# A change to a kernel

A Trainium2 kernel in raw Bass. Each change is traced through the code before it is run; then its result is given, and at the end why.

## The inputs

From the reference program:

~~~python
D_MODEL = 2048
BATCH = 1
SEQ = 256
DEPTH = 1
DEC_BATCH = 8
DEC_SEQ = 4
PAST_LEN = 2048
PAGE_SIZE = 128
CONV_WIDTH = D_MODEL // 2
CONV_K = 3
POOL_WIDTH = D_MODEL // 2
POOL_WINDOWS = (2, 4, 8, 16)
N_POOL_GROUPS = 4
POOL_GROUP = POOL_WIDTH // N_POOL_GROUPS
POOL_STATE = 15
CHUNK = 128
GMLP_WIDTH = D_MODEL // 2
GMLP_HEAD = 128
GMLP_HEADS = GMLP_WIDTH // GMLP_HEAD
N_BRANCH = 3
IN_COLS = 3 * CONV_WIDTH + POOL_WIDTH + 2 * GMLP_WIDTH + N_BRANCH * D_MODEL
N_GROUPS_MOE = 4
EXP_PER_GROUP = 4
N_EXPERTS = N_GROUPS_MOE * EXP_PER_GROUP
TOP_K = 2
D_FF_EXPERT = D_MODEL // 4
EPS = 1e-6
kernel_name = 'hybrid_conv_pool_gmlp_hmoe_step'
_drawn_inputs = setup_inputs
def setup_inputs(seed: int = 0) -> dict:
    key = jax.random.key(seed)
    ks = jax.random.split(key, 32)
    f32 = jnp.float32
    def nrm(k, shape, scale=1.0):
        return jax.random.normal(k, shape, f32) * scale
    D = D_MODEL
    return {
        'x_prompt': nrm(ks[0], (BATCH, SEQ, D)),
        'x_sample': nrm(ks[1], (DEC_BATCH, DEC_SEQ, D)),
        'c_prompt': nrm(ks[2], (BATCH, D)),
        'c_sample': nrm(ks[3], (DEC_BATCH, D)),
        'state_conv': nrm(ks[4], (DEPTH, DEC_BATCH, CONV_K - 1, CONV_WIDTH)),
        'state_pool': nrm(ks[5], (DEPTH, DEC_BATCH, POOL_STATE, POOL_WIDTH)),
        'w_ada': nrm(ks[6], (DEPTH, D, 6 * D), 0.2 * D ** -0.5),
        'b_ada': nrm(ks[7], (DEPTH, 6 * D), 0.01),
        'g_norm1': 1.0 + nrm(ks[8], (DEPTH, D), 0.05),
        'w_in': nrm(ks[9], (DEPTH, D, IN_COLS), D ** -0.5),
        'conv_w': nrm(ks[10], (DEPTH, CONV_K, CONV_WIDTH), CONV_K ** -0.5),
        'pool_w': nrm(ks[11], (DEPTH, N_POOL_GROUPS, POOL_GROUP, POOL_GROUP), POOL_GROUP ** -0.5),
        'pool_scale': 1.0 + nrm(ks[12], (DEPTH, POOL_WIDTH), 0.1),
        'g_v': 1.0 + nrm(ks[13], (DEPTH, GMLP_WIDTH), 0.05),
        'w_s': nrm(ks[14], (DEPTH, GMLP_HEADS, CHUNK, CHUNK), CHUNK ** -0.5),
        'b_s': 1.0 + nrm(ks[15], (DEPTH, GMLP_HEADS, CHUNK), 0.1),
        'w_br': nrm(ks[16], (DEPTH, N_BRANCH, CONV_WIDTH, D), CONV_WIDTH ** -0.5),
        'w_o': nrm(ks[17], (DEPTH, D, D), D ** -0.5),
        'g_norm2': 1.0 + nrm(ks[18], (DEPTH, D), 0.05),
        'w_rg': nrm(ks[19], (DEPTH, D, N_GROUPS_MOE), D ** -0.5),
        'b_rg': nrm(ks[20], (DEPTH, N_GROUPS_MOE), 0.01),
        'w_re': nrm(ks[21], (DEPTH, D, N_EXPERTS), D ** -0.5),
        'b_re': nrm(ks[22], (DEPTH, N_EXPERTS), 0.01),
        'w_gate': nrm(ks[23], (DEPTH, N_EXPERTS, D, D_FF_EXPERT), D ** -0.5),
        'w_up': nrm(ks[24], (DEPTH, N_EXPERTS, D, D_FF_EXPERT), D ** -0.5),
        'w_down': nrm(ks[25], (DEPTH, N_EXPERTS, D_FF_EXPERT, D), D_FF_EXPERT ** -0.5),
        'g_final': 1.0 + nrm(ks[26], (D,), 0.05),
    }
def setup_inputs(seed=0):
    import zlib
    import numpy as np
    out = dict(_drawn_inputs(seed))
    spreads = {}
    factors = {'b_ada': 2.971,
     'pool_scale': 4.403,
     'b_s': 4.389,
     'g_norm2': 4.323,
     'b_rg': 8.0,
     'b_re': 8.0}
    for name, (base, spread) in spreads.items():
        noise = np.random.default_rng([zlib.crc32(name.encode()), seed]).standard_normal(out[name].shape)
        drawn = base * np.exp(spread * noise) if base else spread * noise
        out[name] = __import__('jax').numpy.asarray(drawn.astype(out[name].dtype))
    for name, factor in factors.items():
        out[name] = (out[name] * factor).astype(out[name].dtype)
    return out
~~~

## The kernel

This version passes the check below. Parts that the changes do not touch are left out, as marked.

~~~python
from contextlib import ExitStack
import concourse.bass as bass
from concourse import mybir
from concourse.bass import ds
F32 = mybir.dt.float32
F32R = mybir.dt.float32r
I32 = mybir.dt.int32
ALU = mybir.AluOpType
ACT = mybir.ActivationFunctionType
AX_X = mybir.AxisListType.X
P = 128
D = 2048
KT = D // P
TP = 256
NB, NL = 8, 4
TS = NB * NL
T = TP + TS
TT = [(0, P), (P, P), (TP, TS)]
NSEQ = 1 + NB
W = D // 2
WT = W // P
NPAR = 4
# ... lines 23 to 33 left out
KB = 1024
SQ_BEFORE = 5
ADA1_BLOCKS = 8
ADA_CHUNKS = 4
MIX_TILES = 48
MIX_RING = 6
# ... lines 40 to 66 left out
def build(nc, x_in, c_in, conv_in, pool_in, par_in, inv_in, w_ada, w_mix, w_gt, w_br, w_o, pool_w, w_s, b_s,
          w_r, b_r, w_gate, w_up, w_down, y_out, conv_out, pool_out, v_out):
    ctx = ExitStack()
    with ctx:
# ... lines 71 to 73 left out
        def size(shape):
            n = 4
            for s in shape[1:]:
                n *= s
            return n
        def region(off, end, *parts):
            out = []
            for name, shape, dt in parts:
                out.append(at(name, off, shape, dt))
                off += (size(shape) + 31) // 32 * 32
# ... lines 84 to 90 stand in the diff
        o_y = o_h + 2 * KT * T * 4
        o_p = o_y + 3 * KT * T * 4
        o_end = 229344 - base
        ring8 = [at(f"ring{k}", 8 * KB * k, [P, 4, 512]) for k in range(12)]
        mixw = [at(f"mixw{k}", 8 * KB * k, [P, KT, P]) for k in range(MIX_RING)]
        brw = at("brw", 24 * KB, [P, 3 * WT, P])
        adaw = [at(f"adaw{k}", (36 + 8 * k) * KB, [P, 4, 512]) for k in range(2)]
        dring = [at(f"dring{k}", 8 * KB * k, [P, D]) for k in range(12)]
        wst, = region(48 * KB, 52 * KB, ("wst", [P, WT, P], F32))
        merged, = region(o_m, o_s, ("merged", [P, KT, T], F32))
# ... lines 101 to 118 left out
        h2, = region(o_y + 2 * KT * T * 4, o_p, ("h2", [P, KT, T], F32))
# ... lines 120 to 127 left out
        lasting = (
            ("wr", [P, KT, 32], F32), ("mod", [P, 6 * KT, NSEQ], F32), ("par", [P, N_PAR], F32), ("ident", [P, P], F32),
# ... lines 130 to 133 left out
        wr, mod, par, ident, ones, tri, iota, sel, w4, br, valid, lg, mk, cb, rk, sc, rnd = region(o_p, o_end, *lasting)
        scaled, = region(o_p, o_p + size([P, KT, 32]), ("scaled", [P, 2, 2, TS], F32))
        o_q = o_p + sum((size(shape) + 31) // 32 * 32 for _, shape, _ in lasting)
# ... lines 137 to 142 left out
        pw, inv = region(o_q2, o_end, ("pw", [P, NPAR, 2, 2, P], F32), ("inv", [P, NPAR, 16], F32))
# ... lines 144 to 146 left out
        def rest_rows(t_, f0, n):
            if t_ < 2:
                return tlo[:, t_, f0:f0 + n]
            return tlo_a[0:TS, f0:f0 + n] if f0 < TLO_A else tlo_b[0:TS, f0 - TLO_A:f0 - TLO_A + n]
        print('FREE', o_end - o_q)
        bank = [ctx.enter_context(nc.psum_tensor(f"bank{k}", [P, 512], F32)) for k in range(8)]
# ... lines 153 to 156 left out
        slot_loaded = [sem(f"slot_loaded{k}") for k in range(12)]
# ... lines 158 to 168 left out
        logit_sums, logits_done, htr_done, rank_done = (sem(n) for n in ("logit_sums", "logits_done", "htr_done", "rank_done"))
# ... lines 170 to 175 left out
        yb_ready, vtok_a, sig_ready, mh_ready, thi_ready, exp_ready, lgp_ready = (
            sem(n) for n in ("yb_ready", "vtok_a", "sig_ready", "mh_ready", "thi_ready", "exp_ready", "lgp_ready"))
# ... lines 178 to 181 left out
        vn_ready, vtok_d, yc_ready, merged_ready, ml_ready, x1_ready, tlo_ready, sq15_ready = (
            sem(n) for n in ("vn_ready", "vtok_d", "yc_ready", "merged_ready", "ml_ready", "x1_ready", "tlo_ready", "sq15_ready"))
        exp_in, mk_ready, rounds_ready, oh_ready, gc_ready, xg_d, hid_ready, ye_d, acc_ready, round_ready, y_ready = (
            sem(n) for n in ("exp_in", "mk_ready", "rounds_ready", "oh_ready", "gc_ready", "xg_d", "hid_ready",
                             "ye_d", "acc_ready", "round_ready", "y_ready"))
        pch, consts, masked, ya_ready, d_ready, ybs_ready, ycs_ready, sqs_ready, hs_ready, tlp_ready, yp_ready = (
            sem(n) for n in ("pch", "consts", "masked", "ya_ready", "d_ready", "ybs_ready", "ycs_ready", "sqs_ready",
                             "hs_ready", "tlp_ready", "yp_ready"))
        def mix_unit(it, k):
            if k >= 2 * MIX_RING:
                it, k = it + 1, k - 2 * MIX_RING
            s, h = k // 2, k % 2
            return (mixw[s][:, HALF * h:HALF * (h + 1), :], mix_loaded[s], it * 16 + 16, it * (2 * MIX_RING) + k, k % NSPL)
# ... lines 195 to 208 left out
        def mix_then_gates(it, k):
            return mix_unit(it, k) if it < MIX_IT - 1 or k < 2 * MIX_RING else gate_unit(0, k - 2 * MIX_RING)
        def gates_then_wo(ot, k):
            return gate_unit(ot, k) if ot < KT - 1 or k < GATE_HALVES else wo_unit(0, k - GATE_HALVES)
        from_one = {"tensor": (ada_sel, tr_done, gath_done, st_done), "scalar": (part_ready, st_ready, ye_a), "vector": (mod_ready, merged_ready, hid_ready, acc_ready, ye_d)}
        def slot_uses(k):
            return 16 * (ADA1_BLOCKS // 2) if k < 8 else 0
        block = ctx.enter_context(nc.Block())
        @block.sync
        def _(sp):
            sp.dma_start(xa[:], x_in).then_inc(x_loaded, 16)
            sp.dma_start(cT[:], c_in).then_inc(c_loaded, 16)
            sp.dma_start(par[:], par_in).then_inc(par_loaded, 16)
# ... lines 222 to 235 stand in the diff
                sp.dma_start(mixw[k][:], w_mix[k]).then_inc(mix_loaded[k], 16)
            sp.wait_ge(ada_used, 32)
            sp.dma_start(wst[:], w_s).then_inc(mixpar_loaded, 16)
            sp.dma_start(bs[:], b_s.partition_broadcast(P)).then_inc(mixpar_loaded, 16)
            sp.dma_start(zzs[:], conv_in).then_inc(mixpar_loaded, 16)
            sp.wait_ge(h_ready, 4)
            sp.wait_ge(hp_ready, 4)
            sp.dma_start(pw[:], pool_w).then_inc(mixpar_loaded, 16)
            sp.dma_start(inv[:], inv_in).then_inc(mixpar_loaded, 16)
            sp.wait_ge(consts, 1)
# ... lines 246 to 248 left out
            with sp.Fori(1, MIX_IT) as it:
                for k in range(MIX_RING):
                    sp.wait_ge(lo_ready, it * 12 + (2 * k + 2 - 12))
                    sp.dma_start(mixw[k][:], w_mix[ds(it * MIX_RING + k, 1)].rearrange("a p k c -> p (a k) c"))\
                        .then_inc(mix_loaded[k], 16)
            def gate_load(ot, n, at_value):
                sp.wait_ge(lo_ready, at_value)
                sp.dma_start(mixw[n][:], w_gt[ds(ot * 3 + n, 1)].rearrange("a p k c -> p (a k) c"))\
                    .then_inc(mix_loaded[n], 16)
            def br_load(ot):
                sp.wait_ge(lo_ready, ot * GATE_HALVES + MIX_HALVES)
# ... lines 260 to 266 stand in the diff
            br_load(0)
            sp.wait_ge(mix_mm, WT)
            ada_load(0, 0)
            ada_load(0, 1)
            with sp.Fori(0, KT - 1) as ot:
                ada_load(ot, 2)
                ada_load(ot, 3)
                for n in range(3):
                    gate_load(ot + 1, n, ot * GATE_HALVES + (MIX_HALVES + 2 * n + 2))
                ada_load(ot + 1, 0)
                ada_load(ot + 1, 1)
                br_load(ot + 1)
            ada_load(KT - 1, 2)
            ada_load(KT - 1, 3)
            def wo_load(v, s):
                sp.wait_ge(lo_ready, v * 6 + (WO_BASE + 2 * s + 2 - 6))
                sp.dma_start(mixw[s][:], w_o[ds(v * 3 + s, 1)].rearrange("a p k c -> p (a k) c"))\
                    .then_inc(mix_loaded[s], 16)
            for s in range(3):
                sp.wait_ge(lo_ready, WO_BASE - GATE_HALVES + 2 * s + 2)
                sp.dma_start(mixw[s][:], w_o[s]).then_inc(mix_loaded[s], 16)
            def expert_load(n, c):
# ... lines 289 to 296 stand in the diff
            sp.wait_ge(lo_ready, WO_BASE)
            sp.wait_ge(ada_used, 32 + 4 * KT)
            for c in range(3):
                expert_load(0, c)
            sp.wait_ge(merged_ready, KT + 1)
            sp.dma_start(x1[:], x_in).then_inc(x1_loaded, 16)
            sp.wait_ge(ml_ready, 4)
            for c in (3, 4):
                expert_load(0, c)
            with sp.Fori(1, 5) as v:
# ... lines 307 to 325 left out
            for q in range(4):
                sp.wait_ge(y_ready, q + 1)
                sp.wait_ge(yp_ready, q + 1)
                sp.dma_start(y_out[:, 4 * q:4 * q + 4, :], h2[:, 4 * q:4 * q + 4, :]).then_inc(stores, 16)
# ... lines 330 to 335 left out
        def _(gp):
# ... lines 337 to 341 left out
            gp.memset(ident[:], 0.0)
# ... lines 343 to 346 left out
            select(ident[:], [[-1, P]], 0, 1, ALU.not_equal, 1.0)
# ... lines 348 to 363 left out
            for f in range(WT):
# ... lines 365 to 396 left out
                src, src_s, bufs = pp[:], ps_[:], [pa, pb_]
                for k in range(n):
# ... lines 399 to 401 left out
                    gp.tensor_tensor(dst[:, lo:NPP], src[:, lo:NPP], src[:, lo - s_:NPP - s_], ALU.add)
                    chain.link(gp.tensor_tensor(dst_s[:, :, lo:20], src_s[:, :, lo:20], src_s[:, :, lo - s_:20 - s_],
                                                ALU.add))
                    src, src_s = dst, dst_s
                mean, mean_s = bufs[n % 2][:, 0:NPP], bufs[n % 2][:, NPP:].rearrange("p (b l) -> p b l", l=20)
                gp.tensor_scalar(mean[:, 32:NPP], src[:, 32:NPP], 1.0 / (1 << n), 0.0, ALU.mult, ALU.add)
                gp.tensor_tensor(mean[:, 16:32], src[:, 16:32], inv[:, g, :], ALU.mult)
# ... lines 409 to 433 left out
            gp.wait_ge(ada_sel, ADA1_BLOCKS + KT + 1)
# ... lines 435 to 441 left out
            hs = h2[:, :, TP:T]
# ... lines 443 to 448 left out
            for k, u in enumerate(BY_GPSIMD):
                t_, q = UNITS[u]
                n = TT[t_][1]
                piece = ye[0:n, 512 * (k % 2):512 * (k % 2) + 512]
                gp.wait_ge(thi_ready, u + 1)
                gp.tensor_copy(thi[0:n, t_, 512 * q:512 * q + 512], piece).then_inc(tlp_ready, 1)
                gp.wait_ge(tlp_ready, 2 * k + 1)
                for f in (0, 256):
                    f0 = 512 * q + f
                    last = gp.tensor_tensor(rest_rows(t_, f0, 256), piece[:, f:f + 256],
                                            thi[0:n, t_, f0:f0 + 256].bitcast(F32), ALU.subtract)
                last.then_inc(tlp_ready, 1)
            gp.wait_ge(tlp_ready, 2 * len(BY_GPSIMD))
            gp.memset(ye[:], 0.0).then_inc(tlp_ready, 1)
# ... lines 463 to 465 left out
            for f in range(3, KT, 4):
                chain.link(gp.tensor_scalar(h2[:, f, :], x1[:, f, :], par[:, C_GF + f:C_GF + f + 1], 0.0, ALU.mult, ALU.add))
            gp.wait_ge(rs_ready, 2)
            for f in range(3, KT, 4):
                gp.tensor_tensor(h2[:, f, :], h2[:, f, :], v_rs[:], ALU.mult).then_inc(yp_ready, 1)
        @block.scalar
        def _(act):
# ... lines 473 to 476 left out
            def split_hi(unit):
                src, loaded, value, u, b = unit
                act.wait_ge(loaded, value)
                act.wait_ge(w_used, u + 1)
                act.activation(wh[:, b], src, ACT.Copy).then_inc(hi_ready, 1)
# ... lines 482 to 506 left out
            def mix_step(it, s, unit):
                split_hi(unit(it, 2 * s + 3))
                act.wait_ge(w_used, it * 12 + (2 * s + 2 + NSPL))
                act.activation(proj[:, ds(it * MIX_RING + s, 1), :].rearrange("p a t -> p (a t)"),
                               bank[s][:, 0:T], ACT.Copy).then_inc(tile_saved, 1)
                split_hi(unit(it, 2 * s + 4))
            with act.Fori(0, MIX_IT - 1) as it:
                for s in range(MIX_RING):
                    mix_step(it, s, mix_unit)
# ... lines 516 to 540 left out
            def gates_step(ot, unit):
# ... lines 542 to 547 left out
                save_part(ot + ADA1_BLOCKS)
# ... lines 549 to 558 left out
                    split_hi(wo_unit(v, k))
            for k in range(3, 8):
                split_hi(wo_unit(4, k))
            root(3)
            for f in range(KT):
                act.wait_ge(h_ready, 4 + f + 1)
                act.activation(h2[:, f, 0:TP], h2[:, f, 0:TP], ACT.Identity, bias=mod[:, SH2 + f, 0:1])\
                    .then_inc(hp_ready, 1)
            act.wait_ge(logit_sums, 1)
            act.activation(lgp[:], bank[1][:, 0:T], ACT.Copy).then_inc(lgp_ready, 1)
            def take(u):
                t_, q = UNITS[u]
                n = TT[t_][1]
                act.wait_ge(htr_done, u + 1)
                b = bank[2 + u % 6]
                if u not in BY_GPSIMD:
                    last = act.activation(thi[0:n, t_, 512 * q:512 * q + 512], b[0:n, :], ACT.Copy)
                else:
                    k = BY_GPSIMD.index(u)
                    if k >= 2:
# ... lines 579 to 589 stand in the diff
                    act.wait_ge(gath_done, i * 8 + (2 * q + 1) + 1)
                    act.activation(xg[:, 4 * q:4 * q + 2, :],
                                   bank[4].rearrange("p (a n) -> p a n", a=2) if q % 2 == 0 else
                                   bank[6].rearrange("p (a n) -> p a n", a=2), ACT.Copy).then_inc(xg_a, 1)
                for e in range(EPG):
                    m1 = i * EPG + (e + 1)
                    act.wait_ge(moe_used, m1 * 12 - 4)
                    act.wait_ge(tr_done, i * EPG + e + 1)
                    act.activation(gus[:], bank[0][:], ACT.Copy).then_inc(gu_saved, 1)
                    act.wait_ge(st_done, m1 + 1)
# ... lines 600 to 617 left out
        def _(dve):
# ... lines 619 to 622 left out
            def tt(out, a, b, op):
                return dve.tensor_tensor(out, a, b, op)
            def split_lo(unit):
                src, _, _, u, b = unit
                dve.wait_ge(hi_ready, u + 1)
                tt(wl[:, b], src, wh[:, b].bitcast(F32), ALU.subtract).then_inc(lo_ready, 1)
# ... lines 629 to 639 left out
            def save_mod(n, chunk):
                dve.wait_ge(ada_sel, n + 1 + 1)
                bias = par[:, ds(chunk, 4)].unsqueeze(2).broadcast_to([P, 4, NSEQ])
                tt(mod[:, ds(chunk, 4), :], bank[7][:, 0:4 * NSEQ].rearrange("p (c s) -> p c s", s=NSEQ), bias, ALU.add)\
# ... lines 644 to 648 left out
            def modulate(x, a, shift, q):
                sl = slice(4 * q, 4 * q + 4)
# ... lines 651 to 661 left out
            for q in range(4):
# ... lines 663 to 668 left out
                sl = slice(4 * q, 4 * q + 4)
# ... lines 670 to 672 left out
            with dve.Fori(0, MIX_IT - 1) as it:
                for k in range(3, 15):
                    split_lo(mix_unit(it, k))
# ... lines 676 to 699 left out
            def merged_rests(q):
                dve.wait_ge(mh_ready, q + 1)
                sl = slice(4 * q, 4 * q + 4)
                tt(ml[:, sl, :], merged[:, sl, :], mh[:, sl, :].bitcast(F32), ALU.subtract).then_inc(ml_ready, 1)
            def gates_step(ot, unit):
# ... lines 705 to 708 left out
                dst = merged[:, ds(ot, 1), :].rearrange("p a t -> p (a t)")
# ... lines 710 to 720 left out
                save_mod(ot + ADA1_BLOCKS, ot * 4 + 2 * KT)
# ... lines 722 to 730 left out
            def save_x1(v, s):
                o1 = ds(v * 3 + s, 1)
                gate1 = mod[:, ds(v * 3 + (GT1 + s), 1), :].rearrange("p a s -> p (a s)")
# ... lines 734 to 755 left out
            chain.link(tt(h2[:, :, TP:T].rearrange("p f (b l) -> p f b l", l=NL),
                          x1[:, :, TP:T].rearrange("p f (b l) -> p f b l", l=NL),
                          a2[:, :, 1:NSEQ].unsqueeze(3).broadcast_to([P, KT, NB, NL]), ALU.mult))
            dve.wait_ge(sums_done, 3)
            rsqrt(bank[2][:, 0:T], D, 3)
            dve.sem_inc(rs_ready, 1)
            for f in range(KT):
                dve.scalar_tensor_tensor(h2[:, f, 0:TP], x1[:, f, 0:TP], a2[:, f, 0:1], v_rs[:, 0:TP], ALU.mult,
                                         ALU.mult).then_inc(h_ready, 1)
            def rest(u):
                t_, q = UNITS[u]
                n = TT[t_][1]
                dve.wait_ge(thi_ready, u + 1)
                for f in (0, 256):
                    f0 = 512 * q + f
                    last = tt(rest_rows(t_, f0, 256), bank[2 + u % 6][0:n, f:f + 256],
                              thi[0:n, t_, f0:f0 + 256].bitcast(F32), ALU.subtract)
# ... lines 773 to 779 stand in the diff
            chain.link(last)
            def col(a, n=1):
                return sc[:, :, a:a + n]
            def wide(ap, n):
                return ap.broadcast_to([P, 3, n])
            def reduce(out, src, op):
                chain.link(dve.tensor_reduce(out, src, AX_X, op))
            def top_of(src, m, eq, one, w):
                reduce(col(m), src, ALU.max)
                chain.link(tt(col(eq, 4), src, wide(col(m), 4), ALU.is_equal))
# ... lines 790 to 794 left out
            chain.link(tt(col(26, 4), lg[:, :, 0:4], wide(col(G_MAX), 4), ALU.subtract))
            by_group = mk[:].rearrange("p t (g j) -> p t g j", g=NG)
            def spread(dst, four):
                dve_ = dst.rearrange("p t (g j) -> p t g j", g=NG)
                return tt(dve_, col(OHG, 4).unsqueeze(3).broadcast_to([P, 3, NG, EPG]),
                          four.unsqueeze(2).broadcast_to([P, 3, NG, EPG]), ALU.mult)
            chain.link(tt(by_group, lg[:, :, 4:20].rearrange("p t (g j) -> p t g j", g=NG),
                          col(OHG, 4).unsqueeze(3).broadcast_to([P, 3, NG, EPG]), ALU.mult))
            reduce(col(SEL, 4), by_group.rearrange("p t g j -> p t j g"), ALU.add)
            top_of(col(SEL, 4), M1, EQ, OH1, FIRST)
# ... lines 805 to 812 stand in the diff
            chain.link(tt(col(36), col(36), col(37), ALU.mult))
            chain.link(dve.reciprocal(col(36), col(36)))
            chain.link(tt(col(37), col(36), col(35), ALU.mult))
            chain.link(tt(col(EQ, 4), col(OH1, 4), wide(col(36), 4), ALU.mult))
            chain.link(tt(col(26, 4), col(OH2, 4), wide(col(37), 4), ALU.mult))
            chain.link(tt(col(EQ, 4), col(EQ, 4), col(26, 4), ALU.add))
            chain.link(tt(col(OH1, 4), col(OH1, 4), col(OH2, 4), ALU.add))
# ... lines 820 to 826 stand in the diff
                                                1.0, mk[:], ALU.add, ALU.mult))
            chain.link(dve.tensor_scalar(rk[:, :, 0:NE], rk[:, :, 0:NE], -1.0, None, ALU.add))
            dve.tensor_scalar(rk[:, :, NE:NE + EPG], rk[:, :, 0:EPG], -float(CAP), None, ALU.add)
            def one_hot(four):
                tt(oh[:].rearrange("p t (e c) -> p t e c", e=EPG),
                   iota[:].unsqueeze(1).unsqueeze(1).broadcast_to([P, 3, EPG, CAP]),
                   rk[:, :, four].unsqueeze(3).broadcast_to([P, 3, EPG, CAP]), ALU.is_equal).then_inc(oh_ready, 1)
            one_hot(slice(0, EPG))
            chain.link(dve.tensor_reduce(sc[:, 0, 8:8 + NE], bank[1][:, 64:64 + 3 * NE].rearrange(
                "p (t e) -> p e t", e=NE), AX_X, ALU.add))
            dve.tensor_scalar(sc[:, 0, 1:6], iota[:, 0:5], float(CAP), None, ALU.mult)
            chain.link(dve.tensor_reduce(sc[:, 0, 0:1], sc[:, 0, 8:8 + NE], AX_X, ALU.max))
# ... lines 839 to 845 stand in the diff
                b = 4 + 2 * (j % 2)
                for h in range(2):
                    last = tt(smp(scaled[:, j % 2, h, :]), smp(bank[b + h][:, TP:T]), seqs(mod[:, GT2 + 8 * h + j, :]), ALU.mult)
                last.then_inc(dch, 1)
                for h in range(2):
                    f = 8 * h + j
                    dve.scalar_tensor_tensor(x1[:, f, 0:TP], bank[b + h][:, 0:TP], mod[:, GT2 + f, 0:1], x1[:, f, 0:TP],
                                             ALU.mult, ALU.add)
                chain.after()
                tt(x1[:].rearrange("p (h j) t -> p h j t", h=2)[:, :, j, TP:T],
                   x1[:].rearrange("p (h j) t -> p h j t", h=2)[:, :, j, TP:T], scaled[:, j % 2], ALU.add).then_inc(acc_ready, 1)
            def experts(i, g):
                chain.loop(i, 8 * EPG)
                four = ds(g * EPG, EPG)
# ... lines 860 to 867 left out
                for e in range(EPG):
# ... lines 869 to 871 left out
                    if e == EPG - 1:
                        dve.wait_ge(gc_ready, i + 1)
                        one_hot(ds(g * EPG + EPG, EPG))
# ... lines 875 to 894 left out
            for q in range(4):
                for f in range(4 * q, 4 * q + 3):
                    last = dve.scalar_tensor_tensor(h2[:, f, :], x1[:, f, :], par[:, C_GF + f:C_GF + f + 1], v_rs[:],
# ... lines 898 to 900 left out
        def _(pe):
# ... lines 902 to 904 left out
            mm = pe.matmul
            def sums(src, n, b, q_of):
                for f in range(n):
# ... lines 908 to 910 left out
                    last = mm(bank[b][:, 0:T], ones[:], src[:, f, :], start=f == 0, stop=f == n - 1)
                last.then_inc(sums_done, 1)
            sums.quarter = 0
            def ada_chunk(buf, j, loaded, value):
                pe.wait_ge(loaded, value)
                for q in range(4):
                    last = mm(bank[6][32 * q:32 * q + 32, :], cT[:, 4 * j + q, :], buf[:, q, :], start=j == 0,
                              stop=j == ADA_CHUNKS - 1, tile_position=(0, 32 * q))
                last.then_inc(ada_used, 1)
            def ada_select(n):
                pe.wait_ge(part_ready, n + 1 + 1)
                pe.wait_ge(mod_ready, n + 1)
                for c in range(4):
                    last = mm(bank[7][:, NSEQ * c:NSEQ * c + NSEQ], part[:, P * c:P * c + P], sel[:, 0:NSEQ], start=True, stop=True)
# ... lines 925 to 928 left out
            with pe.Fori(0, ADA1_BLOCKS // 2) as it:
                for b in range(2):
                    n = it * 2 + b
                    pe.wait_ge(part_ready, n + 1)
                    for j in range(ADA_CHUNKS):
                        ada_chunk(ring8[4 * b + j], j, slot_loaded[4 * b + j], it * 16 + 16)
                    ada_select(n)
            def half(unit, b, hi, lo, first, start, stop):
                _, _, _, u, s = unit
                pe.wait_ge(lo_ready, u + 1)
                for k in range(HALF):
                    out = bank[b][:, 0:T]
                    mm(out, wh[:, s, k, :], hi[:, first + k, :], start=start and k == 0, stop=False)
                    mm(out, wh[:, s, k, :], lo[:, first + k, :], start=False, stop=False)
                    last = mm(out, wl[:, s, k, :], hi[:, first + k, :], start=False, stop=stop and k == HALF - 1)
                last.then_inc(w_used, 1)
            def tile(unit_of, it, k, b, hi, lo):
                half(unit_of(it, k), b, hi, lo, 0, True, False)
                half(unit_of(it, k + 1), b, hi, lo, HALF, False, True)
            def mix_tile(it, s):
                pe.wait_ge(tile_saved, it * MIX_RING + (s + 1))
                pe.wait_ge(hl_ready, 2)
                half(mix_unit(it, 2 * s), s, hh, hl, 0, True, False)
                pe.wait_ge(hl_ready, 4)
                half(mix_unit(it, 2 * s + 1), s, hh, hl, HALF, False, True)
            with pe.Fori(0, MIX_IT - 1) as it:
                for s in range(MIX_RING):
                    mix_tile(it, s)
            def vtr(u):
                tt, half_ = u // 2, u % 2
                c0, n = TT[tt]
                if tt >= 1:
                    pe.wait_ge(vtok_a if half_ == 0 else vtok_d, tt)
                for f in range(4):
                    last = mm(bank[6 + half_][0:n, P * f:P * f + P], proj[:, 4 * WT + 4 * half_ + f, c0:c0 + n],
                              ident[:], start=True, stop=True)
                last.then_inc(vtr_done, 1)
            for s in range(MIX_RING):
                mix_tile(MIX_IT - 1, s)
                if s == 0:
                    pe.wait_ge(masked, 1)
                    for f in range(WT):
# ... lines 971 to 974 left out
                        for k in range(2):
                            last = mm(bank[6 + f % 2][:, 0:T], pw[:, g, k, f % 2, :], proj[:, 4 * (2 * g + k) + 3, :],
# ... lines 977 to 988 left out
            for h in range(WT):
# ... lines 990 to 994 left out
                for c in range(2):
                    mm(b[:, P * c:P * c + P], vtok[:, c, P * h:P * h + P], wst[:, h, :], start=True, stop=True)
                mm(b[:, TP:T], vtok[0:TS, 2, P * h:P * h + P], bd[:, h, :], start=True, stop=True).then_inc(mix_mm, 1)
# ... lines 998 to 1003 left out
            def gates_step(ot):
                for n in range(3):
                    pe.wait_ge(sig_ready, ot * 3 + (n + 1))
                    tile(gate_unit, ot, 2 * n, n, hh, hl)
                    if n == 0:
                        pe.wait_ge(part_ready, ot + ADA1_BLOCKS + 1)
                        for j in range(2):
                            ada_chunk(adaw[j], j, ada_loaded[j], ot * 32 + 16)
                for j in range(2, 4):
                    ada_chunk(adaw[j % 2], j, ada_loaded[j % 2], ot * 32 + 32)
                pe.wait_ge(merged_ready, ot + 1)
                for n in range(3):
                    branch(ot, n)
                    if n == 1:
                        ada_select(ot + ADA1_BLOCKS)
# ... lines 1019 to 1027 left out
                    half(wo_unit(v, 2 * s + 1), s, mh, ml, HALF, False, True)
            pe.wait_ge(x1_ready, 16)
            tile(wo_unit, 5, 0, 0, mh, ml)
            pe.wait_ge(sqs_ready, 1)
            mm(bank[2][:, 0:T], ones[:], sqs[:], start=True, stop=False)
            pe.wait_ge(sq15_ready, 1)
            mm(bank[2][:, 0:T], ones[:], lgp[:], start=False, stop=True).then_inc(sums_done, 1)
            def logits(q):
                for c in range(4):
                    pe.wait_ge(hp_ready, 4 + 4 * q + c + 1)
                    last = mm(bank[1][32 * c:32 * c + 32, 0:T], wr[:, 4 * q + c, :], h2[:, 4 * q + c, :], start=q == 0,
                              stop=q == 3, tile_position=(0, 32 * c))
                if q == 3:
                    last.then_inc(logit_sums, 1)
            def turn(units):
                for u in units:
                    t_, q = UNITS[u]
                    c0, n = TT[t_]
                    if u >= 6:
                        pe.wait_ge(thi_ready, u - 5)
                        pe.wait_ge(tlo_ready, sum(k not in BY_GPSIMD for k in range(u - 5)))
                    for f in range(4):
                        last = mm(bank[2 + u % 6][0:n, P * f:P * f + P], h2[:, 4 * q + f, c0:c0 + n], ident[:],
# ... lines 1051 to 1068 stand in the diff
            mm(bank[1][:, NE:3 * NE].rearrange("p (t e) -> p t e", e=NE), ones[:],
# ... lines 1070 to 1075 stand in the diff
                for h in range(2):
                    rows = slice(64 * h, 64 * h + 64)
                    last = mm(bank[b + h][:, 0:T], ye[rows, P * j:P * j + P], sT[e_before % 2][rows, :], start=True,
                              stop=True, tile_position=(64 * h, 0))
                last.then_inc(scat_done, 1)
            def experts(i):
                pe.wait_ge(oh_ready, i + 1)
                pe.wait_ge(acc_ready, i * (8 * EPG) + 1)
                def gather(dp):
                    b = 4 + dp % 4
                    if dp >= 4:
                        pe.wait_ge(xg_d if dp % 2 else xg_a, i * 4 + (dp // 2 - 1))
                    for d in range(2):
                        f0 = P * (2 * dp + d)
                        for t_, (_, n) in enumerate(TT):
                            mm(bank[b][:, 256 * d:256 * d + 256], thi[0:n, t_, f0:f0 + P], oh[0:n, t_, :],
                               start=t_ == 0, stop=False)
                            last = mm(bank[b][:, 256 * d:256 * d + 256], rest_rows(t_, f0, P), oh[0:n, t_, :],
                                      start=False, stop=t_ == 2)
                    last.then_inc(gath_done, 1)
                for dp in range(4):
                    gather(dp)
                for e in range(EPG):
                    m = i * EPG + e
                    slots = slice(CAP * e, CAP * e + CAP)
                    pe.wait_ge(st_ready, m + 1)
                    if e == 0:
                        pe.wait_ge(gc_ready, i + 1)
                    for c in range(4):
                        pe.wait_ge(slot_loaded[(2 * c + 3) % 12], m * 16 + (16 + slot_uses((2 * c + 3) % 12)))
                        pe.wait_ge(slot_loaded[(2 * c + 4) % 12], m * 16 + (16 + slot_uses((2 * c + 4) % 12)))
                        gate, up = ring8[(2 * c + 3) % 12], ring8[(2 * c + 4) % 12]
                        if e == 0:
                            pe.wait_ge(xg_a, i * 4 + (c + 1))
                            pe.wait_ge(xg_d, i * 4 + (c + 1))
                        for k in range(4):
                            kt = 4 * c + k
                            a = mm(bank[0][0:CAP, :], xg[:, kt, slots], gate[:, k, :], start=kt == 0, stop=kt == KT - 1,
                                   tile_position=(0, 0))
                            b = mm(bank[0][CAP:2 * CAP, :], xg[:, kt, slots], up[:, k, :], start=kt == 0,
                                   stop=kt == KT - 1, tile_position=(0, CAP))
# ... lines 1117 to 1122 stand in the diff
                            if e == 0:
                                pe.wait_ge(xg_a, i * 4 + 4)
                                pe.wait_ge(xg_d, i * 4 + 4)
                            pe.wait_ge(ye_a, m + 1)
                            pe.wait_ge(ye_d, m + 1)
                        if c > 0:
                            scatter(c - 1, e + 1, m * 8)
                    for j in (3, 4, 5):
                        scatter(j, e + 1, m * 8)
                    pe.wait_ge(gu_saved, m + 1)
                    for t_, (c0, n) in enumerate(TT):
                        for h in range(2):
                            last = mm(bank[0][CAP * h:CAP * h + CAP, c0:c0 + n], gc[0:n, t_, e], ident[0:n, 0:n],
                                      start=True, stop=True, tile_position=(0, CAP * h))
                    last.then_inc(st_done, 1)
                    for f in range(FT):
                        last = mm(bank[1][:, P * f:P * f + P], gus[:, P * f:P * f + P], ident[:], start=True, stop=True)
                    last.then_inc(tr_done, 1)
                    for j in (6, 7):
                        scatter(j, e + 1, m * 8)
                    pe.wait_ge(hid_ready, m + 1 + 1)
                    for c in range(FT):
                        k = (c + 11) % 12
                        pe.wait_ge(slot_loaded[k], m * 16 + (16 + slot_uses(k)))
                        for b in range(2):
                            for h in range(2):
                                last = mm(bank[2 + b][CAP * h:CAP * h + CAP, :], hid[:, c, :],
# ... lines 1150 to 1158 stand in the diff
                with pe.Fori(0, NG) as g:
                    experts(r * NG + g)
            pe.wait_ge(ye_a, rounds * NE + 1)
            pe.wait_ge(ye_d, rounds * NE + 1)
            for j in range(11):
                if j < 8:
                    scatter(j, NE - 1, rounds * (8 * NE))
                if j >= 3:
                    pe.wait_ge(sqs_ready, j - 3 + 2)
                    last = mm(bank[0][:, 0:T], ones[:], sq4[:, j - 3, :], start=j == 3, stop=j == 10)
            last.then_inc(sums_done, 1)
def kernel(x_prompt, x_sample, c_prompt, c_sample, state_conv, state_pool, w_ada, b_ada, g_norm1, w_in,
           conv_w, pool_w, pool_scale, g_v, w_s, b_s, w_br, w_o, g_norm2, w_rg, b_rg, w_re, b_re,
           w_gate, w_up, w_down, g_final):
    import numpy as np
    import concourse.bacc as bacc
    from concourse.bass_utils import run_bass_kernel_spmd
    (x_prompt, x_sample, c_prompt, c_sample, state_conv, state_pool, w_ada, b_ada, g_norm1, w_in, conv_w, pool_w,
     pool_scale, g_v, w_s, b_s, w_br, w_o, g_norm2, w_rg, b_rg, w_re, b_re, w_gate, w_up, w_down, g_final) = (
        np.asarray(a) for a in (
            x_prompt, x_sample, c_prompt, c_sample, state_conv, state_pool, w_ada, b_ada, g_norm1, w_in, conv_w, pool_w,
# ... lines 1180 to 1185 stand in the diff
    pool = np.pad(tiles(state_pool[0].transpose(2, 0, 1)), ((0, 0), (0, 0), (0, 0), (1, NL))).swapaxes(0, 1)
    params = np.concatenate(
        [tiles(v[0]) for v in (b_ada, g_norm1, g_norm2)] + [tiles(g_final)] + [tiles(v[0]) for v in (g_v, pool_scale)]
        + [tiles(conv_w[0].T).reshape(P, -1)], axis=1)
    inv = np.array([[1.0 / min(t + 1, 2 << g) for t in range(16)] for g in range(NPAR)], np.float32)
    inv = np.broadcast_to(inv, (P, NPAR, 16))
    w_t = w_in[0].reshape(KT, P, -1, P).transpose(2, 1, 0, 3)
    bg, cg, hc, pl, u, v = (w_t[WT * k:WT * k + WT] for k in range(6))
    w_mix = np.concatenate([np.stack([cg, hc, bg, pl], axis=1).reshape(4 * WT, P, KT, P), v, u])
    w_gt = w_t[MIX_TILES:].reshape(3, KT, P, KT, P).swapaxes(0, 1).reshape(3 * KT, P, KT, P)
    w_brt = w_br[0].reshape(3 * WT, P, KT, P).transpose(2, 1, 0, 3)
# ... lines 1197 to 1206 stand in the diff
    nc = bacc.Bacc("TRN2", target_bir_lowering=False, num_devices=1)
    args = [nc.dram_tensor(k, a.shape, mybir.dt.from_np(a.dtype), kind="ExternalInput").ap() for k, a in arrays.items()]
    args += [nc.dram_tensor(f"out_{k}", s, F32, kind="ExternalOutput").ap() for k, s in outs.items()]
    build(nc, *args)
    got = run_bass_kernel_spmd(nc, [arrays], core_ids=[0]).results[0]
    y = got["out_y"].transpose(2, 1, 0).reshape(T, D)
    conv = got["out_conv_state"].transpose(2, 3, 1, 0).reshape(1 + NB, 2, W)
    pool = got["out_pool_state"].reshape(WT, P, 1 + NB, PST).transpose(2, 3, 0, 1).reshape(1 + NB, PST, W)
    v = got["out_v"].transpose(2, 1, 0).reshape(1, NB, NL, W)
    return (y[:TP].reshape(1, TP, D), y[TP:].reshape(NB, NL, D), conv[:1][None], pool[:1][None], conv[1:][None],
            pool[1:][None], v)
~~~

## The check

Each version is built for the chip and then run in the instruction-level simulator with its race detector on. The run must end, and the outputs must be finite and agree with the reference within bounds. A version can fail by a data race, a semaphore race, a deadlock, NaN or inf, wrong values, a read of memory that it has not written, or a refusal by the build. The simulator fills memory that was never written with NaN and refuses most reads of bytes that still belong to an earlier tile. The race detector takes semaphore waits and drains, with what follows from them, as order. Queue order serves between TensorE's matmuls and transposes, except in the row-tile case below; on another engine it does not order a compute instruction's write after an earlier compute instruction's read, whatever the distance. It also counts as data races, when nothing orders them, two engines on one PSUM bank and 32-partition quadrant, reads included; two matmuls from different row tiles of one tiling mode into one bank and quadrant; and two Pool instructions in which different Q7 cores both read or both write the same 16 partitions, the cores being counted from each operand's start partition. A wait on an engine's compute instruction covers its earlier compute instructions. Most reads of SBUF or PSUM bytes last written under another tensor's name are refused, padding included.

## Change 1, to the kernel above

~~~diff
--- before.py
+++ after.py
@@ -84,7 +84,7 @@
             assert off <= end, (parts[0][0], off, end)
             return out
         UNITS = [(t_, q) for q in range(4) for t_ in range(3)]
-        BY_GPSIMD = (1, 4, 7)
+        BY_GPSIMD = (0, 2, 4, 7)
         o_m = 52 * KB
         o_s = o_m + KT * T * 4
         o_h = o_s + 2 * NSPL * HALF * P * 4 + 2 * KB
@@ -222,14 +222,14 @@
             sp.dma_start(wr[:], w_r).then_inc(par_loaded, 16)
             sp.dma_start(br[:], b_r.partition_broadcast(P)).then_inc(par_loaded, 16)
             def ada_src(blk, j):
-                return w_ada.rearrange("(k p) n -> p k n", p=P)[:, 4 * j:4 * j + 4, blk]
+                return w_ada[blk, j:j + 1].rearrange("a b p k n -> p (a b k) n")
             for k in range(8):
-                sp.dma_start(ring8[k][:], ada_src(slice(KT * P * (k // 4), KT * P * (k // 4) + 512), k % 4))\
+                sp.dma_start(ring8[k][:], ada_src(slice(4 * (k // 4), 4 * (k // 4) + 1), k % 4))\
                     .then_inc(slot_loaded[k], 16)
             with sp.Fori(0, 3) as it:
                 for k in range(8):
                     sp.wait_ge(ada_used, it * 8 + (k + 1))
-                    sp.dma_start(ring8[k][:], ada_src(ds(it * 512 + (512 + KT * P * (k // 4)), 512), k % 4))\
+                    sp.dma_start(ring8[k][:], ada_src(ds(it + (1 + 4 * (k // 4)), 1), k % 4))\
                         .then_inc(slot_loaded[k], 16)
             for k in range(MIX_RING):
                 sp.wait_ge(ada_used, 24 + k + 1)
@@ -260,7 +260,7 @@
                 sp.dma_start(brw[:], w_br[ds(ot, 1)].rearrange("a p k c -> p (a k) c")).then_inc(br_loaded, 16)
             def ada_load(ot, j):
                 sp.wait_ge(ada_used, ot * 4 + (32 + j - 1))
-                sp.dma_start(adaw[j % 2][:], ada_src(ds(ot * 512 + ADA1_BLOCKS * 512, 512), j))\
+                sp.dma_start(adaw[j % 2][:], ada_src(ds(ot + ADA1_BLOCKS, 1), j))\
                     .then_inc(ada_loaded[j % 2], 16)
             for n in range(3):
                 gate_load(0, n, 2 * (MIX_TILES - MIX_RING + n) + 2)
@@ -289,8 +289,8 @@
                 k = (c + 3) % 12
                 e = ds(n, 1)
                 if c < 8:
-                    src = (w_up if c % 2 else w_gate)[e].rearrange("a (k p) n -> p (a k) n", p=P)
-                    sp.dma_start(ring8[k][:], src[:, 4 * (c // 2):4 * (c // 2) + 4, :]).then_inc(slot_loaded[k], 16)
+                    src = (w_up if c % 2 else w_gate)[e, c // 2:c // 2 + 1].rearrange("a b p k n -> p (a b k) n")
+                    sp.dma_start(ring8[k][:], src).then_inc(slot_loaded[k], 16)
                 else:
                     src = w_down[e].rearrange("a (k p) n -> p (a k) n", p=P)
                     sp.dma_start(dring[k][:], src[:, c - 8, :]).then_inc(slot_loaded[k], 16)
@@ -579,11 +579,11 @@
                         act.wait_ge(tlp_ready, 2 * k - 2)
                     last = act.activation(ye[0:n, 512 * (k % 2):512 * (k % 2) + 512], b[0:n, :], ACT.Copy)
                 last.then_inc(thi_ready, 1)
-            for u in range(7):
+            for u in range(8):
                 take(u)
             act.wait_ge(exp_in, 1)
             act.activation(sc[:, :, 31:36], sc[:, :, 26:31], ACT.Exp).then_inc(exp_ready, 1)
-            for u in range(7, 12):
+            for u in range(8, 12):
                 take(u)
             def experts(i):
                 for q in range(4):
@@ -773,7 +773,7 @@
                 last.then_inc(tlo_ready, 1)
             dve.memset(sT[1][:], 0.0)
             chain.link(dve.memset(lg[:], 0.0))
-            rest(0)
+            rest(1)
             dve.wait_ge(logits_done, 1)
             for t_, (_, n) in enumerate(TT):
                 last = tt(lg[0:n, t_, :], bank[0][0:n, 32 * t_:32 * t_ + NR], br[0:n, :], ALU.add)
@@ -805,8 +805,8 @@
             chain.link(dve.scalar_tensor_tensor(col(SEL, 4), col(OH1, 4), -BIG, col(SEL, 4), ALU.mult, ALU.add))
             top_of(col(SEL, 4), M2, EQ, OH2, FIRST)
             tt(col(30), col(M2), col(M1), ALU.subtract).then_inc(exp_in, 1)
-            rest(2)
             rest(3)
+            rest(5)
             dve.wait_ge(exp_ready, 1)
             reduce(col(36), col(31, 4), ALU.add)
             chain.link(dve.tensor_scalar(col(37), col(35), 1.0, None, ALU.add))
@@ -820,7 +820,6 @@
             chain.link(tt(col(OHG, 4), col(OHG, 4), valid[:].unsqueeze(2).broadcast_to([P, 3, 4]), ALU.mult))
             spread(mk[:], col(OH1, 4)).then_inc(mk_ready, 1)
             chain.link(spread(cb[:], col(EQ, 4)))
-            rest(5)
             rest(6)
             dve.wait_ge(rank_done, 1)
             chain.link(dve.scalar_tensor_tensor(rk[:, :, 0:NE], bank[1][:, 0:3 * NE].rearrange("p (t e) -> p t e", e=NE),
@@ -839,7 +838,7 @@
             chain.link(tt(sc[:, 0, 1:6], sc[:, 0, 0:1].broadcast_to([P, 5]), sc[:, 0, 1:6], ALU.is_gt))
             chain.link(dve.tensor_reduce(sc[:, 0, 6:7], sc[:, 0, 1:6], AX_X, ALU.add))
             dve.tensor_copy(rnd[:, 0:1], sc[:, 0, 6:7]).then_inc(rounds_ready, 1)
-            for u in (8, 9, 10, 11):
+            for u in range(8, 12):
                 rest(u)
             def save_scat(j, total):
                 dve.wait_ge(scat_done, total + (j + 1))
@@ -1051,18 +1050,14 @@
                                   start=True, stop=True)
                     last.then_inc(htr_done, 1)
             pe.wait_ge(hs_ready, 2)
-            logits(0)
-            logits(1)
-            turn((0, 1))
-            logits(2)
-            turn((2,))
-            logits(3)
-            turn((3,))
+            for q in range(4):
+                logits(q)
+            turn((0,))
             pe.wait_ge(lgp_ready, 1)
             for t_, (c0, n) in enumerate(TT):
                 last = mm(bank[0][0:n, 32 * t_:32 * t_ + NR], lgp[:, c0:c0 + n], sel[:], start=True, stop=True)
             last.then_inc(logits_done, 1)
-            turn(range(4, 12))
+            turn(range(1, 10))
             pe.wait_ge(mk_ready, 1)
             marks = mk[:].rearrange("p t e -> p (t e)")
             mm(bank[1][:, 0:3 * NE], tri[:], marks, start=True, stop=False)
@@ -1070,6 +1065,7 @@
                mk[:, 0:1, :].broadcast_to([P, 2, NE]), start=False, stop=False)
             mm(bank[1][:, 2 * NE:3 * NE], ones[:], mk[:, 1, :], start=False, stop=True)
             mm(bank[1][:, 64:64 + 3 * NE], ones[:], marks, start=True, stop=True).then_inc(rank_done, 1)
+            turn((10, 11))
             def scatter(j, e_before, total):
                 b = 4 + 2 * (j % 2)
                 pe.wait_ge(acc_ready, total + max(j - 1, 0) + 1)
@@ -1117,6 +1113,9 @@
                         a.then_inc(moe_used, 1)
                         b.then_inc(moe_used, 1)
                         if c == 0 and e == 0:
+                            pe.wait_ge(thi_ready, 12)
+                            pe.wait_ge(tlo_ready, 12 - len(BY_GPSIMD))
+                            pe.wait_ge(tlp_ready, 2 * len(BY_GPSIMD) + 1)
                             for dp in range(4, 8):
                                 gather(dp)
                         if c == 1:
@@ -1150,9 +1149,9 @@
                                           dring[k][:, 1024 * h + 512 * b:1024 * h + 512 * b + 512], start=c == 0,
                                           stop=c == FT - 1, tile_position=(0, CAP * h))
                         last.then_inc(moe_used, 1)
-            pe.wait_ge(thi_ready, 12)
-            pe.wait_ge(tlo_ready, 12 - len(BY_GPSIMD))
-            pe.wait_ge(tlp_ready, 2 * len(BY_GPSIMD) + 1)
+            pe.wait_ge(thi_ready, 6)
+            pe.wait_ge(tlo_ready, 3)
+            pe.wait_ge(tlp_ready, 6)
             pe.wait_ge(rounds_ready, 1)
             rounds = pe.value_load(rnd[0:1, 0:1], min_val=1, max_val=-(-T // CAP))
             with pe.Fori(0, rounds) as r:
@@ -1180,6 +1179,8 @@
             pool_scale, g_v, w_s, b_s, w_br, w_o, g_norm2, w_rg, b_rg, w_re, b_re, w_gate, w_up, w_down, g_final))
     def tiles(a):
         return a.reshape(-1, P, *a.shape[1:]).swapaxes(0, 1)
+    def chunks(a):
+        return a.reshape(ADA_CHUNKS, 4, P, -1, 512).transpose(3, 0, 2, 1, 4)
     x = np.concatenate([x_prompt.reshape(TP, D), x_sample.reshape(TS, D)]).T
     c = np.pad(np.concatenate([c_prompt, c_sample]).T, ((0, 0), (0, 32 - NSEQ)))
     conv = np.pad(tiles(state_conv[0].transpose(2, 0, 1)), ((0, 0), (0, 0), (0, 0), (0, NL)))
@@ -1197,10 +1198,10 @@
     w_ot = w_o[0].reshape(KT, P, KT, P).transpose(2, 1, 0, 3)
     pw = pool_w[0].reshape(NPAR, 2, P, 2, P).transpose(2, 0, 1, 3, 4)
     arrays = {
-        "x": tiles(x), "c": tiles(c), "conv": conv, "pool": pool, "params": params, "inv": inv, "w_ada": w_ada[0],
+        "x": tiles(x), "c": tiles(c), "conv": conv, "pool": pool, "params": params, "inv": inv, "w_ada": chunks(w_ada[0]),
         "w_mix": w_mix, "w_gt": w_gt, "w_br": w_brt, "w_o": w_ot, "pool_w": pw, "w_s": w_s[0].transpose(2, 0, 1),
         "b_s": b_s[0], "w_r": tiles(np.pad(np.concatenate([w_rg[0], w_re[0]], axis=1), ((0, 0), (0, 32 - NR)))),
-        "b_r": np.concatenate([b_rg[0], b_re[0]]), "w_gate": w_gate[0], "w_up": w_up[0], "w_down": w_down[0],
+        "b_r": np.concatenate([b_rg[0], b_re[0]]), "w_gate": np.stack([chunks(a)[0] for a in w_gate[0]]), "w_up": np.stack([chunks(a)[0] for a in w_up[0]]), "w_down": w_down[0],
     }
     arrays = {f"in_{k}": np.ascontiguousarray(a) for k, a in arrays.items()}
     outs = {"y": (P, KT, T), "conv_state": (P, WT, 1 + NB, 2), "pool_state": (WT, P, (1 + NB) * PST), "v": (P, WT, TS)}
~~~

### Trace

1. The hunks, in order.
- `BY_GPSIMD` goes from (1, 4, 7) to (0, 2, 4, 7): touches `thi`, `tlo`, `tlo_a`/`tlo_b`, `ye`, `tlp_ready`, `tlo_ready`.
- `ada_src` and three callers index `w_ada` by block number; `ring8`, `adaw`.
- `expert_load` indexes `w_gate`/`w_up` by chunk.
- ScalarE: takes 0..7 precede the Exp, takes 8..11 follow.
- VectorE: `rest(1)`; then `rest(3)`, `rest(5)`; `rest(6)`; then 8..11.
- TensorE: four `logits`, `turn((0,))`, `turn(range(1, 10))`, and `turn((10, 11))` after `rank_done`; banks 2 to 7.
- The waits `thi_ready` 12, `tlo_ready` 8, `tlp_ready` 9 move in front of gathers 4..7.
- The waits before the expert loop drop to 6, 3, 6.
- Host: `chunks` relays `w_ada`, `w_gate`, `w_up`.

2. Weight layouts. `w_ada[0]` is [2048, 12288]; `chunks` reshapes to (4, 4, 128, 24, 512) and transposes to [24 blocks, j, p, k, n], row = 512j + 128k + p. That matches the old `[:, 4 * j:4 * j + 4, blk]`. Blocks: old columns 0 and 2048 are blocks 0 and 4. In the loop, `it * 512 + 512 + 2048 * (k // 4)` is block `it + 1 + 4 * (k // 4)`: 1 and 5 first, 3 and 7 last. `ot + 8` runs 8..23, inside 24. `w_gate` becomes [16, 4, 128, 4, 512], and `c // 2` runs 0..3. The grouped axes a and b have size 1, so each source is [128, 4, 512], the shape of `ring8[k]`. The same values land in the same slots.

3. Units. u = 3q + t_, bank 2 + u % 6. Units 0..5 use banks 2..7 (q = 0, 1); units 6..11 use banks 2..7 again (q = 2, 3). VectorE handles 1, 3, 5, 6, 8, 9, 10, 11, which raise `tlo_ready` to 1..8; 12 - 4 = 8 agrees. GpSimd k = 0..3 handles 0, 2, 4, 7 and raises `tlp_ready` to 8; the memset makes 9, equal to 2·4 + 1.

4. GpSimd and `ye`. Can `take` overwrite a piece still being read? k = 2 (unit 4) reuses columns 0:512 after `tlp_ready` 2, the last subtract of k = 0. k = 3 (unit 7) reuses 512:1024 after 4, the end of k = 1. Unit 2 has n = 32: it reads `ye[0:32, 512:1024]`, written by `take(2)` before `thi_ready` 3, and writes through `rest_rows(2, 0, 256)` and `rest_rows(2, 256, 256)`. All printed slices start at index 0 and none is in PSUM. The allocations of `tlo_a`, `tlo_b` and `ye` are left out. `gp.wait_ge(tlp_ready, 2 * k + 1)` orders the copy before the subtract.

5. Is there a cycle? `rest(1)` needs `thi_ready` 2, hence `htr_done` 2, hence `turn(1)`, which follows only `lgp_ready`; ScalarE raises that before any take. The waits in `turn`:
- u = 6: thi 1, tlo 0.
- u = 7: thi 2, tlo 1 (`rest(1)`).
- u = 8: thi 3, tlo 1.
- u = 9: thi 4, tlo 2 (`rest(3)`).
- u = 10: thi 5, tlo 2.
- u = 11: thi 6, tlo 3 (`rest(5)`).

`take(7)` needs `htr_done` 8 and `tlp_ready` 4, both reachable without VectorE passing `rest(1)`. `rest(3)` and `rest(5)` need thi 4 and 6 and precede `exp_ready`. The Exp follows `take(7)` and `exp_in`. `mk_ready` follows, `rest(6)` needs thi 7, `rank_done` follows `turn(9)`. Every wait has its producer upstream, so the prologue runs through.

6. Bank reuse inside `turn`. Unit u ≥ 6 overwrites the bank of u - 6. Unit 6 follows `take(0)` (GpSimd unit, ScalarE the only PSUM reader). Unit 7 follows `take(1)` and `rest(1)`; 8 follows `take(2)`; 9 follows `rest(3)`; 10 follows `take(4)`; 11 follows `rest(5)`. Each `rest(u)` reads after `thi_ready` u + 1, so ScalarE and VectorE are apart on a bank. `turn((0,))` writes bank 2, last read by `rsqrt(bank[2]...)`; VectorE's `h_ready` increments follow that read, and `hp_ready` 20 in `logits(3)` carries the order to TensorE.

7. Data read by gathers 0..3. f0 = 128·(2dp + d) runs 0..896, columns 0..1023, so q = 0, 1 and units 0..5. `thi_ready` 6 covers the takes, `tlo_ready` 3 covers rests 1, 3, 5, `tlp_ready` 6 covers GpSimd units 0, 2, 4. Gathers 4..7 read units 6..11 after 12, 8, 9. The first `scatter`, at c = 1, reads `ye` after `tlp_ready` 9. The SBUF operands are all written and ordered.

8. Banks written by gathers 0..3. `b = 4 + dp % 4` gives banks 4, 5, 6, 7, all 128 partitions, 512 columns. These banks hold units 8, 9, 10, 11, read by `take(u)` and by `rest(u)` at `bank[2 + u % 6][0:n, f:f + 256]`. Does any wait put those reads before `gather(0)`? The printed waits between `turn((10, 11))` and `gather(0)`:
- `thi_ready` 6, `tlo_ready` 3, `tlp_ready` 6: units up to 5.
- `rounds_ready` 1: raised by `dve.tensor_copy(rnd...)`, which stands before `for u in range(8, 12): rest(u)`. It covers `rest(6)` and thi 7 only.
- `oh_ready` 1: raised by `one_hot(slice(0, EPG))`, earlier still.
- `acc_ready` 1: listed in `from_one`, and `save_scat` cannot have run yet because it waits for scatters that TensorE issues later.

`gather` itself waits only when `dp >= 4`. The old waits of 12 and `12 - len(BY_GPSIMD)` closed this gap; they now stand after gathers 0..3 and after the first gate and up matmuls. So the matmul `mm(bank[4][:, 0:256], ..., start=True)` is unordered with `take(8)` and `rest(8)` on bank 4, quadrant 0, and likewise banks 5, 6, 7 with units 9, 10, 11 on all quadrants. VectorE starts `rest(8)` straight after the instruction that releases TensorE. The Trainium skill, "PSUM — Partial Sum Buffer", states that two engines on one bank and quadrant collide with no arbitration, even at different columns. The write can also replace the turned values before they are saved.

9. A second pair from the same cause. ScalarE's `experts(0)` copies bank 4 or 6 into `xg` after `gath_done` only. Nothing ties that read to `rest(8)` or `rest(10)` on VectorE, so two engines may read one bank and quadrant unordered. This comes after the pair in step 8.

10. Semaphores and space. `thi_ready`, `tlo_ready`, `tlp_ready` and `htr_done` each keep one incrementing engine, and the moved waits are met again at once on later trips since nothing raises or clears them afterwards in the printed lines. No allocation changes size.

11. Weighing. Layouts, counts and the prologue order hold. The fault met first is the write of gathers 0..3 into banks 4..7 against the reads of units 8..11; the missing order holds on every schedule, since no semaphore chain links them. Wrong values in `thi` and `tlo` could follow but depend on timing and show only at the end. The run is expected to stop on a PSUM data race at the first gathers of the first expert round.

Verdict before the run: it fails with a data race (chance of passing: 4 in 100).

### Result

The version failed with a data race.

~~~text
PsumBankConflict: PSUM bank conflict (core 0): PE WRITE(bank4) and the earlier Activation READ(bank4) both use PSUM bank 4, partitions 0-31, and nothing orders them: the earlier instruction is Activation instruction #454 and engine PE is only synchronized with Activation instructions through #453.
Prior Instruction I-1912 : ACT Activation wait:S[htr_done]>=9 out=[dt.float32r@thi_110_set+5120:[[6144, 32], [1, 512]]] in=[dt.float32@bank4_set:[[512, 32], [1, 512]], 0, 1, 0] func=ActivationFunctionType.Copy  update:S[thi_ready]++1
Current Instruction I-4941 :  PE Matmult wait:S[acc_ready]>=R[PE_tmp_4938] out=[dt.float32@bank4_set:[[512, 128], [1, 256]]] in=[dt.float32r@oh_153_set:[[768, 128], [1, 256]], dt.float32r@thi_110_set:[[6144, 128], [1, 128]]] start_tensor_calc=True stop_tensor_calc=False tile_size=(128, 128) tile_position=(0, 0) 
~~~

## Trying a fix

Step 8 found it: Activation #454, waiting for `htr_done` 9, is `take(8)`; PE I-4941 is `gather(0)`, both on bank 4. The repair must order `gather(0)` to `gather(3)` after takes and rests 8 to 11: `thi_ready` 12, `tlo_ready` 8. GpSimd handles none, so `tlp_ready` 6 stays.

~~~diff
--- before.py
+++ after.py
@@ -1150,6 +1150,6 @@
                                           stop=c == FT - 1, tile_position=(0, CAP * h))
                         last.then_inc(moe_used, 1)
-            pe.wait_ge(thi_ready, 6)
-            pe.wait_ge(tlo_ready, 3)
+            pe.wait_ge(thi_ready, 12)
+            pe.wait_ge(tlo_ready, 12 - len(BY_GPSIMD))
             pe.wait_ge(tlp_ready, 6)
             pe.wait_ge(rounds_ready, 1)
~~~

The two counts cover every ScalarE and VectorE read of banks 4 to 7, so the first gathers and the later `xg` copies are ordered too. No cycle arises: `turn((10, 11))` precedes the waits, and the rests need only takes. The remaining risk is that `gather(0)` to `gather(3)` and the `xg` copies may still overlap unit 7 on GpSimd and the `ye` memset, and the left-out allocations could alias there. That is a modest risk. Chance of passing: 86 in 100.

The patched version passed the check.

The pass confirms that the two raised counts close the race, and that the `ye` memset and left-out allocations, at which the forecast guessed, raise no fault in the simulator; the patched version was not run on a chip. The patch cures the fault. It gives up starting `gather(0)` to `gather(3)` before units 8 to 11 are saved, but keeps `tlp_ready` 6. Waits of `thi_ready` `9 + dp` and `tlo_ready` `5 + dp` before each of `gather(0)` to `gather(3)` look sufficient (not run).

## Why change 1 failed

The rule is the message's and that of the Trainium skill, "PSUM — Partial Sum Buffer": two engines on one bank and quadrant need a semaphore order. Before the change, `thi_ready` 12 and `tlo_ready` `12 - len(BY_GPSIMD)` before the expert loop supplied it.

By that page a chip does not arbitrate: an overlap raises `PSUM_COLLISION` and readers mostly get wrong data, and an early write would replace unsaved values.

The trace in hindsight. Step 8 decided it. It is false in "units 9, 10, 11 on all quadrants": unit 11 has t_ = 2 and n = 32, so bank 7 conflicts on partitions 0-31 only. It is also false in saying that `rounds_ready` covers "`rest(6)` and thi 7 only": VectorE waits for `exp_ready` before it, so it covers ScalarE through `take(7)` and the Exp, which still stops short of `take(8)`. Its reading of `acc_ready` 1 rested on `from_one`, whose use is left out; the message confirms that this wait does not reach `take(8)`. Step 4 rested on left-out allocations. Step 5 is false in calling `htr_done` 8 reachable without VectorE passing `rest(1)`: the turn of unit 7 waits for `tlo_ready` 1, which `rest(1)` raises; no cycle follows, since `rest(1)` needs only `thi_ready` 2. The second pair of step 9 was not reached in the failing run. In the patched version the gathers follow `tlo_ready` 8, so `gath_done` orders ScalarE's copies after the rests on banks 4 and 6.

To carry over. When a wait before a phase is lowered to cover only the data that the phase reads, list the PSUM banks that the phase writes too. Check that the last ScalarE and VectorE reader of each such bank is still covered by a wait on TensorE.
